# A change to a kernel

A Trainium2 kernel in Tile. Each change is traced through the code before it is run; then its result is given, and at the end why.

## The inputs

From the reference program:

~~~python
D_MODEL = 1024
BATCH = 1
SEQ = 1024
DEPTH = 1
DEC_BATCH = 1
DEC_SEQ = 256
PAST_LEN = 128
N_MIXERS = 2
CONV_WIDTH = 3
MLSTM_HEADS = 8
QK_DIM = D_MODEL // (2 * MLSTM_HEADS)
V_DIM = D_MODEL // MLSTM_HEADS
QK_W = MLSTM_HEADS * QK_DIM
MLSTM_PROJ = 2 * QK_W + 2 * D_MODEL + 4 * MLSTM_HEADS
CHUNK = 128
D_FF = -(-8 * D_MODEL // (3 * 256)) * 256
EPS = 1e-6
kernel_name = "hybrid_conv_mlstm_bidir_encoder"
_drawn_inputs = setup_inputs
def setup_inputs(seed: int = 0) -> dict:
    key = jax.random.key(seed)
    ks = jax.random.split(key, 16)
    n_conv = (DEPTH + N_MIXERS - 1) // N_MIXERS
    n_ml = DEPTH // N_MIXERS
    H = MLSTM_HEADS
    nrm = lambda k, s, scale: jax.random.normal(k, s, jnp.float32) * scale
    gb = jax.random.normal(ks[7], (n_ml, 4 * H), jnp.float32)
    gate_offset = jnp.concatenate([jnp.zeros((H,)), 3.0 * jnp.ones((H,)),
                                   jnp.zeros((H,)), 3.0 * jnp.ones((H,))]).astype(jnp.float32)
    return {
        "x_prompt": nrm(ks[0], (BATCH, SEQ, D_MODEL), 1.0),
        "x_sample": nrm(ks[1], (DEC_BATCH, DEC_SEQ, D_MODEL), 1.0),
        "norms": 1.0 + nrm(ks[2], (DEPTH, 4, D_MODEL), 0.05),
        "conv_w_in": nrm(ks[3], (n_conv, D_MODEL, 3 * D_MODEL), D_MODEL ** -0.5),
        "conv_w": nrm(ks[4], (n_conv, CONV_WIDTH, D_MODEL), CONV_WIDTH ** -0.5),
        "conv_w_out": nrm(ks[5], (n_conv, D_MODEL, D_MODEL), D_MODEL ** -0.5),
        "mlstm_w_in": nrm(ks[6], (n_ml, D_MODEL, MLSTM_PROJ), D_MODEL ** -0.5),
        "mlstm_b_gate": gate_offset + 0.3 * gb,
        "mlstm_norm": 1.0 + nrm(ks[8], (n_ml, D_MODEL), 0.05),
        "mlstm_w_out": nrm(ks[9], (n_ml, D_MODEL, D_MODEL), D_MODEL ** -0.5),
        "ffn_w_in": nrm(ks[10], (DEPTH, D_MODEL, 2 * D_FF), D_MODEL ** -0.5),
        "ffn_w_out": nrm(ks[11], (DEPTH, D_FF, D_MODEL), D_FF ** -0.5),
    }
def setup_inputs(seed=0):
    import zlib
    import numpy as np
    out = dict(_drawn_inputs(seed))
    spreads = {}
    factors = {}
    for name, (base, spread) in spreads.items():
        noise = np.random.default_rng([zlib.crc32(name.encode()), seed]).standard_normal(out[name].shape)
        drawn = base * np.exp(spread * noise) if base else spread * noise
        out[name] = __import__('jax').numpy.asarray(drawn.astype(out[name].dtype))
    for name, factor in factors.items():
        out[name] = (out[name] * factor).astype(out[name].dtype)
    return out
~~~

## The kernel

This version passes the check below.

~~~python
from contextlib import ExitStack
import concourse.bass as bass
import concourse.tile as tile
from concourse import mybir
from concourse._compat import with_exitstack
from concourse.masks import make_identity
F32 = mybir.dt.float32
F32R = mybir.dt.float32r
BF16 = mybir.dt.bfloat16
AF = mybir.ActivationFunctionType
ALU = mybir.AluOpType
P = 128
D = 1024
KD = D // P
KH = KD // 2
H = D // 2
SEQ_P, SEQ_S = 1024, 256
T = SEQ_P + SEQ_S
NT = T // P
F = 2816
KF = F // P
KP = KF // 2
EPS = 1e-6
CH = [(0, 512), (512, 512), (1024, 256)]
UNITS = [(0, 4), (1, 5), (2, 6), (3, 7), (8, 9)]
HALF = len(UNITS) * P
GROUPS = [[0]] + [[j, j + 1] for j in range(1, KP, 2)]
SLOTS = 23
@with_exitstack
def encoder_kernel(ctx: ExitStack, tc: tile.TileContext, xT, x, g0T, gB, cwT, w1, w2, w3, w4, out_p, out_s):
    nc = tc.nc
    PS = bass.MemoryType.PSUM
    const = ctx.enter_context(tc.tile_pool(name="const", bufs=1))
    tmp = ctx.enter_context(tc.tile_pool(name="tmp", bufs=3))
    mem = ctx.enter_context(tc.tile_pool(name="mem", bufs=1))
    ps = ctx.enter_context(tc.tile_pool(name="ps", bufs=8, space=PS))
    dram = ctx.enter_context(tc.tile_pool(name="dram", bufs=1, space=bass.MemoryType.DRAM))
    free = {
        "b": [f"b{i}" for i in range(SLOTS)],
        "a": [f"a{i}" for i in range(3)],
        "s": [f"s{i}" for i in range(2)],
    }
    held = {}
    def get(name, shape, dt=F32, kind="b"):
        tag = free[kind].pop(0)
        t = mem.tile([P, *shape], dt, tag=tag, name=name)
        held[id(t)] = (t, tag)
        return t
    def put(*tiles):
        for t in tiles:
            tag = held.pop(id(t))[1]
            free[tag[0]].append(tag)
    nhalf = const.tile([P, 4], F32, tag="nhalf", name="nhalf")
    nc.vector.memset(nhalf, -0.5)
    g0 = const.tile([P, KD], F32, tag="g0", name="g0")
    nc.scalar.dma_start(g0, g0T)
    warm = const.tile([P, 4], F32, tag="warm", name="warm")
    nc.scalar.activation(warm, nhalf, AF.Copy)
    cw = const.tile([P, 3, KD], F32, tag="cw", name="cw")
    ident = const.tile([P, P], F32, tag="ident", name="ident")
    make_identity(nc, ident)
    x1d = dram.tile([NT, P, D], F32, tag="x1d", name="x1d")
    actd = dram.tile([len(UNITS), KP, P, 14 * P], F32, tag="actd", name="actd")
    def f32(ap):
        return ap.bitcast(F32)
    def split(hi, lo, src):
        nc.scalar.activation(hi, src, AF.Copy)
        nc.vector.tensor_tensor(out=lo, in0=src, in1=f32(hi), op=ALU.subtract)
    def sub(out, a, b):
        nc.vector.tensor_tensor(out=out, in0=a, in1=b, op=ALU.subtract)
    def add(out, a, b):
        return nc.vector.tensor_tensor(out=out, in0=a, in1=b, op=ALU.add)
    def mul(out, a, b):
        nc.vector.tensor_tensor(out=out, in0=a, in1=b, op=ALU.mult)
    def copy(out, a):
        nc.scalar.activation(out, a, AF.Copy)
    def new_ps(name):
        return ps.tile([P, 512], F32, tag="mm", name=name)
    def new_tmp(name):
        return tmp.tile([P, 512], F32, tag="ta", name=name, bufs=6)
    def rstd(dst, sums, n, pin=lambda ins: ins):
        pin(nc.vector.tensor_scalar(out=dst, in0=sums, scalar1=1.0 / D, scalar2=EPS, op0=ALU.mult, op1=ALU.add))
        nc.gpsimd.tensor_tensor(out=dst, in0=dst, in1=nhalf[:, :n], op=ALU.pow)
    def small(n, name, dt=F32):
        return tmp.tile([P, 4], dt, tag="small", name=name, bufs=8)[:, :n]
    def sumsq(parts, name, pin=lambda ins: ins):
        acc = small(2, name)
        for h, src in enumerate(parts):
            junk = new_tmp(f"j_{name}_{h}")
            nc.scalar.activation(junk, src, AF.Square, accum_out=acc[:, h : h + 1])
        tot = small(1, name + "t")
        pin(nc.vector.tensor_tensor(out=tot, in0=acc[:, 0:1], in1=acc[:, 1:2], op=ALU.add))
        rstd(tot, tot, 1, pin)
        return tot
    def halves(ap):
        return [ap[:, :H], ap[:, H:]]
    class Feat:
        def __init__(self, name, dt=F32, kinds=None):
            self.t = {(kh, c): get(f"{name}{kh}{c}", [KH, 512], dt) for kh in (0, 1) for c in (0, 1)}
            self.t[2] = get(f"{name}2", [KD, 256], dt)
        def ap(self, c, k):
            return self.t[2][:, k] if c == 2 else self.t[k // KH, c][:, k % KH]
        def tiles(self, i):
            if i >= 8:
                return [(0, KD, self.t[2][:, :, (i - 8) * P : (i - 7) * P])]
            t0 = i % 4 * P
            return [(kh * KH, KH, self.t[kh, i // 4][:, :, t0 : t0 + P]) for kh in (0, 1)]
        def put(self):
            put(*self.t.values())
    TERMS = ((0, 0), (0, 1), (1, 0))
    xf = Feat("x")
    hf = [Feat("hh", F32R), Feat("hl", F32R)]
    ones = const.tile([P, P], F32R, tag="ones", name="ones")
    nc.scalar.activation(ones, ident, AF.Copy, scale=0.0, bias=1.0)
    UW = T + 4
    u = get("u", [UW], kind="a")
    for col in (0, SEQ_P + 1, SEQ_P + 2, UW - 1):
        nc.vector.memset(u[:, col : col + 1], 0.0)
    r1 = get("r1", [T], kind="a")
    r2 = get("r2", [T], kind="a")
    def u_off(t):
        return 1 + t if t < SEQ_P else 3 + t
    idle = new_tmp("idle")
    nc.vector.memset(idle, 0.0)
    warmup = new_ps("warmup")
    for j in range(2):
        nc.tensor.matmul(warmup, idle[:, :P], idle, start=j == 0, stop=j == 1)
    def load_x(c, k0, k1):
        t0, n = CH[c]
        src = xT[k0:k1, :, t0 : t0 + n].rearrange("k p t -> p k t")
        dst = xf.t[2] if c == 2 else xf.t[k0 // KH, c]
        nc.sync.dma_start(dst if c == 2 else dst[:, k0 % KH : (k1 - 1) % KH + 1], src)
    stage = [get(f"stage{i}", [KH, 3 * P]) for i in (0, 1)]
    wd = w1.rearrange("(s d) p (k c) -> d k p s c", s=3, k=KD)
    for k in range(KD):
        load_x(0, k, k + 1)
        nc.sync.dma_start(stage[k // KH][:, k % KH].rearrange("p (s c) -> p s c", s=3), wd[0, k])
    nc.sync.dma_start(cw, cwT)
    def split_x(c, ks=range(KD)):
        for k in ks:
            s = g0[:, k : k + 1]
            nc.scalar.activation(hf[0].ap(c, k), xf.ap(c, k), AF.Copy, scale=s)
            nc.vector.scalar_tensor_tensor(
                out=hf[1].ap(c, k), in0=xf.ap(c, k), scalar=s, in1=f32(hf[0].ap(c, k)),
                op0=ALU.mult, op1=ALU.subtract,
            )
    rx = {}
    def sumsq_x(c):
        n = CH[c][1]
        rx[c] = small(n // P, f"rx{c}")
        for i2 in range(n // P // 2):
            rows = get(f"rows{c}_{i2}", [2, D])
            for h in range(2):
                i = 2 * i2 + h
                nc.sync.dma_start(rows[:, h], x[CH[c][0] // P + i])
                nc.scalar.activation(rows[:, h], rows[:, h], AF.Square, accum_out=rx[c][:, i : i + 1])
            put(rows)
    def stats(c):
        t0, n = CH[c]
        rstd(rx[c], rx[c], n // P)
        r = [small(n // P, f"r{p}{c}", F32R) for p in "hl"]
        split(*r, rx[c])
        bc = new_ps(f"bc{c}")
        dg = get(f"dg{c}", [2, n], F32R)
        for j in range(2):
            for i in range(n // P):
                nc.vector.tensor_scalar(
                    out=dg[:, j, i * P : (i + 1) * P], in0=ident, scalar1=f32(r[j][:, i : i + 1]),
                    scalar2=None, op0=ALU.mult,
                )
            nc.tensor.matmul(bc[:, :n], ones, dg[:, j], start=j == 0, stop=j == 1)
        put(dg)
        copy(r1[:, t0 : t0 + n], bc[:, :n])
        nc.scalar.activation(r2[:, t0 : t0 + n], bc[:, :n], AF.Square)
    pt, tb, cs = {}, {}, {}
    wt, raw = {}, {}
    ORDER = [("w1", s * KD + d) for d in range(KD) for s in (1, 2, 0)] + [("w2", k) for k in range(KD)]
    N1 = 3 * KD
    srcs = {"w1": w1, "w2": w2}
    def load_w(n):
        if n < len(ORDER) and n not in raw and n not in wt:
            kind, a = ORDER[n]
            raw[n] = get(f"{kind}r{n}", [D], kind="s")
            nc.sync.dma_start(raw[n], srcs[kind][a])
    def ensure_w(n):
        if n < len(ORDER) and n not in wt:
            load_w(n)
            wt[n] = get(f"{ORDER[n][0]}s{n}", [2, D], F32R)
            split(wt[n][:, 0], wt[n][:, 1], raw[n])
            put(raw.pop(n))
            load_w(n + 1)
    def mm1(n, chunks):
        s, d = (1, 2, 0)[n % 3], n // 3
        for c in chunks:
            pt[s, c] = new_ps(f"p{s}{d}_{c}")
        for k in range(KD):
            sl = slice(k * P, (k + 1) * P)
            for j, (w, part) in enumerate(TERMS):
                for c in chunks:
                    nc.tensor.matmul(
                        pt[s, c][:, : CH[c][1]], wt[n][:, w, sl], hf[part].ap(c, k),
                        start=k == 0 and j == 0, stop=k == KD - 1 and j == 2,
                    )
    def evac_c(d, c):
        t0, n = CH[c]
        cs[c] = new_tmp(f"cs{d}_{c}")
        mul(cs[c][:, :n], pt[1, c][:, :n], r2[:, t0 : t0 + n])
    def evac_v(d, c):
        t0, n = CH[c]
        uo = u_off(t0)
        mul(u[:, uo : uo + n], cs[c][:, :n], pt[2, c][:, :n])
    def conv(d, c):
        t0, n = CH[c]
        uo = u_off(t0) - 1
        tb[c] = new_tmp(f"tb{d}_{c}")
        t = tb[c][:, :n]
        nc.scalar.activation(t, u[:, uo : uo + n], AF.Copy, scale=cw[:, 0, d : d + 1])
        for j in (1, 2):
            nc.vector.scalar_tensor_tensor(
                out=t, in0=u[:, uo + j : uo + j + n], scalar=cw[:, j, d : d + 1], in1=t,
                op0=ALU.mult, op1=ALU.add,
            )
        mul(t, t, r1[:, t0 : t0 + n])
    def evac_b(d, c):
        n = CH[c][1]
        mul(zf.ap(c, d), tb[c][:, :n], pt[0, c][:, :n])
    for s in (1, 2, 0):
        pt[s, 0] = new_ps(f"p{s}0_0")
    for i in range(3):
        wt[i] = get(f"w1s{i}", [2, D], F32R)
    for k in range(KD):
        split_x(0, [k])
        for i in range(3):
            sl = slice(k * P, (k + 1) * P)
            src = (1, 2, 0)[i] * P
            split(wt[i][:, 0, sl], wt[i][:, 1, sl], stage[k // KH][:, k % KH, src : src + P])
        for i, s in enumerate((1, 2, 0)):
            sl = slice(k * P, (k + 1) * P)
            for j, (w, part) in enumerate(TERMS):
                nc.tensor.matmul(
                    pt[s, 0], wt[i][:, w, sl], hf[part].ap(0, k),
                    start=k == 0 and j == 0, stop=k == KD - 1 and j == 2,
                )
    put(*stage)
    load_x(1, 0, 4)
    load_x(1, 4, 8)
    split_x(1)
    sumsq_x(0)
    load_x(2, 0, 8)
    mm1(0, [1])
    split_x(2)
    xf.put()
    zf = Feat("z")
    mm1(1, [1])
    stats(0)
    evac_c(0, 0)
    evac_v(0, 0)
    sumsq_x(1)
    mm1(2, [1])
    sumsq_x(2)
    mm1(0, [2])
    mm1(1, [2])
    stats(1)
    evac_c(0, 1)
    evac_v(0, 1)
    conv(0, 0)
    evac_b(0, 0)
    put(wt.pop(0), wt.pop(1))
    ensure_w(3)
    mm1(2, [2])
    put(wt.pop(2))
    stats(2)
    evac_c(0, 2)
    evac_v(0, 2)
    ensure_w(4)
    for c in (1, 2):
        conv(0, c)
        evac_b(0, c)
    for n in range(3, N1):
        s, d = (1, 2, 0)[n % 3], n // 3
        ensure_w(n + 2)
        mm1(n, range(3))
        put(wt.pop(n))
        for c in range(3):
            {1: evac_c, 2: evac_v, 0: evac_b}[s](d, c)
        if s == 2:
            for c in range(3):
                conv(d, c)
    put(u, r1, r2)
    hf[0].put()
    hf[1].put()
    for k in range(KD):
        ensure_w(N1 + k)
    w2t = [wt.pop(N1 + k) for k in range(KD)]
    gb = get("gb", [2, D])
    for i in (0, 1):
        nc.sync.dma_start(gb[:, i], gB[i].partition_broadcast(P))
    ar = {(kh, c): get(f"ar{kh}{c}", [KH, 512]) for kh in (0, 1) for c in (0, 1)}
    hs = [get(f"hs{p}", [KD, 256], F32R) for p in "hl"]
    hts, mx, zs = {}, {}, {}
    def transposes(i):
        for q in range(2):
            o = new_ps(f"tr{i}_{q}")
            for k in range(4):
                nc.tensor.transpose(
                    o[:, k * P : (k + 1) * P], hts[i][:, (4 * q + k) * P : (4 * q + k + 1) * P], ident
                )
            ov = o.rearrange("p (k t) -> p k t", k=4)
            if i < 8:
                t0 = i % 4 * P
                dst = ar[q, i // 4][:, :, t0 : t0 + P]
                if q:
                    nc.vector.tensor_copy(dst, ov)
                else:
                    copy(dst, ov)
            else:
                t0 = (i - 8) * P
                split(*(h[:, 4 * q : 4 * q + 4, t0 : t0 + P] for h in hs), ov)
        put(hts.pop(i))
    def split_z(i):
        zs[i] = get(f"zs{i}", [2, KD, P], F32R)
        for k0, n, src in zf.tiles(i):
            split(zs[i][:, 0, k0 : k0 + n], zs[i][:, 1, k0 : k0 + n], src)
    def mm2(*tiles, ks=range(KD)):
        for i in tiles:
            if i not in mx:
                mx[i] = [new_ps(f"mx{i}_{h}") for h in range(2)]
        for k in ks:
            for i in tiles:
                for j, (w, part) in enumerate(TERMS):
                    for h in range(2):
                        nc.tensor.matmul(
                            mx[i][h], zs[i][:, part, k], w2t[k][:, w, h * H : (h + 1) * H],
                            start=k == 0 and j == 0, stop=k == KD - 1 and j == 2,
                        )
    def after_mm2(i):
        put(zs.pop(i))
        xt = xts.pop(i)
        o = mx.pop(i)
        r = sumsq(o, f"n1_{i}")
        x1 = get(f"x1_{i}", [D], kind="a")
        for h in range(2):
            sl = slice(h * H, (h + 1) * H)
            nc.vector.scalar_tensor_tensor(
                out=x1[:, sl], in0=o[h], scalar=r, in1=gb[:, 0, sl], op0=ALU.mult, op1=ALU.mult
            )
        add(x1, x1, xt)
        put(xt)
        nc.sync.dma_start(x1d[i], x1)
        r = sumsq(halves(x1), f"n2_{i}")
        hts[i] = get(f"ht{i}", [D], kind="s")
        nc.vector.scalar_tensor_tensor(out=hts[i], in0=x1, scalar=r, in1=gb[:, 1], op0=ALU.mult, op1=ALU.mult)
        put(x1)
    ORDER2 = [i for uu in UNITS for i in uu]
    xts = {}
    def load_xt(i):
        xts[i] = get(f"xt{i}", [D], kind="a")
        nc.sync.dma_start(xts[i], x[i])
    raw3, tr3, t3 = {}, {}, {}
    seen = set()
    def load_w3(f):
        if f < KF:
            raw3[f] = get(f"w3r{f}", [4, 512])
            nc.sync.dma_start(raw3[f][:, 0:4:3], w3[f].rearrange("p (b c) -> p b c", b=2))
            nc.sync.dma_start(raw3[f][:, 1:3], w3[KF + f].rearrange("p (b c) -> p b c", b=2))
    def sums(tr, rw):
        sub(tr[:, 0:2], rw[:, 1:3], rw[:, 0:2])
        sub(tr[:, 2], rw[:, 2], tr[:, 0])
        sub(tr[:, 3], rw[:, 3], tr[:, 2])
    def make(f, what):
        if f >= KF:
            return
        if what == "sums":
            tr3[f] = get(f"w3t{f}", [4, 512])
            sums(tr3[f], raw3[f])
            return
        src = {"g": lambda: raw3[f][:, 0:4:3], "u": lambda: raw3[f][:, 1:3],
               "t13": lambda: tr3[f][:, 0:2], "t24": lambda: tr3[f][:, 2:4]}[what]()
        t = get(f"w3{what}{f}", [2, 2, 512], F32R)
        split(t[:, 0], t[:, 1], src)
        t3[what, f] = t
        seen.add((what, f))
        if what == "u":
            put(raw3.pop(f))
        if what in ("t13", "t24") and {("t13", f), ("t24", f)} <= seen:
            put(tr3.pop(f))
    cb = {}
    def make_c(name, src):
        cb[name] = [get(f"{name}{p}", [KH, 512], F32R) for p in "hl"]
        for k in (0, 2):
            split(cb[name][0][:, k : k + 2], cb[name][1][:, k : k + 2], src[:, k : k + 2])
    def product(out, stat, mov, first, last, n=512):
        for k in range(KH):
            for j, (w, part) in enumerate(TERMS):
                nc.tensor.matmul(
                    out[:, :n], stat(w, k), mov(part, k),
                    start=first and k == 0 and j == 0, stop=last and k == KH - 1 and j == 2,
                    skip_group_check=not first and n == 512,
                )
    load_xt(ORDER2[0])
    load_xt(ORDER2[1])
    split_z(ORDER2[0])
    split_z(ORDER2[1])
    for n, i in enumerate(ORDER2):
        last = n == NT - 1
        if n == 0:
            mm2(i, ORDER2[1])
        elif n > 1:
            mm2(i, ks=range(KH))
            if last:
                put(*w2t[:KH])
            transposes(ORDER2[n - 2])
            mm2(i, ks=range(KH, KD))
        if last:
            put(*w2t[KH:])
        after_mm2(i)
        if n and not last:
            split_z(ORDER2[n + 1])
            load_xt(ORDER2[n + 1])
        if n == 6:
            put(*(zf.t[kh, c] for kh in (0, 1) for c in (0, 1)))
            load_w3(0)
            make(0, "g")
        if n == 8:
            put(zf.t[2])
            make_c("a11", ar[0, 0])
            make(0, "sums")
    a11, a12, a21, a22 = ar[0, 0], ar[1, 0], ar[0, 1], ar[1, 1]
    make_c("a12", a12)
    s3 = get("s3", [KH, 512])
    sub(s3, a11, a21)
    add(a21, a21, a22)
    sub(a11, a21, a11)
    make(0, "t24")
    make_c("s2", a11)
    make(0, "t13")
    make_c("s1", a21)
    make_c("s3", s3)
    put(s3, a21)
    transposes(ORDER2[-2])
    transposes(ORDER2[-1])
    put(gb)
    make_c("a22", a22)
    make(0, "u")
    sub(a12, a12, a11)
    make_c("s4", a12)
    put(a11, a12, a22)
    act = {}
    def spill(j):
        a, b = act.pop(2 * j), act.pop(2 * j + 1)
        a11, a21, a12, a22 = a[:, 0], a[:, 1], b[:, 0], b[:, 1]
        def part(c, src):
            st = get(f"st{j}_{c}", [2, HALF], F32R, kind="s")
            split(st[:, 0], st[:, 1], src)
            for p in range(2):
                nc.sync.dma_start(
                    actd[:, j, :, (2 * c + p) * P : (2 * c + p + 1) * P].rearrange("u p t -> p u t"),
                    f32(st[:, p]).rearrange("p (u t) -> p u t", t=P),
                )
            put(st)
        part(A11, a11)
        part(A12, a12)
        part(A22, a22)
        add(a21, a21, a22)
        part(S1, a21)
        sub(a11, a21, a11)
        part(S2, a11)
        sub(a22, a22, a11)
        part(S3, a22)
        sub(a12, a12, a11)
        part(S4, a12)
        put(a, b)
    def ffn_in(f):
        def W(what, b):
            return lambda w, k: t3[what, f][:, w, b, k * P : (k + 1) * P]
        def C(name):
            return lambda part, k: cb[name][part][:, k]
        def S(k0):
            return lambda part, k: hs[part][:, k0 + k]
        def done(what, *names):
            if what:
                put(t3.pop((what, f)))
            if f == KF - 1:
                for name in names:
                    put(*cb.pop(name))
                while 0 not in made and free["b"]:
                    step()
        late = f == 0
        X, Y, Z = (new_ps(f"{q}{f}") for q in "xyz")
        SG, SU = (new_ps(f"{q}{f}") for q in ("sg", "su"))
        c11, c12, c22, g2 = (new_tmp(f"{q}{f}") for q in ("c11_", "c12_", "c22_", "g2_"))
        a = get(f"act{f}", [2, HALF], kind="a")
        act[f] = a
        product(X, W("g", 0), C("a11"), True, True)
        copy(c11, X)
        if not late:
            product(SG, W("g", 0), S(0), True, False, 256)
        done(None, "a11")
        product(Y, W("g", 1), C("a12"), True, True)
        add(c11, c11, Y)
        nc.scalar.activation(c11, c11, AF.Silu)
        if not late:
            product(SG, W("g", 1), S(KH), False, True, 256)
            done("g", "a12")
            make(f + 1, "g")
        load_w3(f + 2 if f else 1)
        if f:
            make(f + 1, "sums")
        product(X, W("t24", 0), C("s2"), False, True)
        done(None, "s2")
        copy(c12, X)
        product(Z, W("t13", 0), C("s1"), True, True)
        product(X, W("t13", 1), C("s3"), False, True)
        copy(c22, X)
        add(c22, c22, Z)
        done("t13", "s1", "s3")
        if f:
            make(f + 1, "t13")
            product(SU, W("u", 0), S(0), True, False, 256)
        product(X, W("t24", 1), C("a22"), False, True)
        done("t24", "a22")
        nc.scalar.activation(g2, X, AF.Silu)
        mul(a[:, 1, :512], g2, c22)
        if f:
            make(f + 1, "t24")
            product(SU, W("u", 1), S(KH), False, True, 256)
        else:
            make(1, "g")
            make(1, "sums")
        product(Z, W("u", 1), C("s4"), False, True)
        add(c12, c12, Z)
        mul(a[:, 0, :512], c11, c12)
        if late:
            for o, what in ((SG, "g"), (SU, "u")):
                for b in (0, 1):
                    product(o, W(what, b), S(b * KH), b == 0, b == 1, 256)
            done("g")
            make(1, "t24")
            load_w3(2)
        done("u", "s4")
        if late:
            make(1, "t13")
        make(f + 1, "u")
        gs = new_tmp(f"gs{f}")
        nc.scalar.activation(gs[:, :256], SG[:, :256], AF.Silu)
        mul(
            a[:, :, 512:HALF],
            gs[:, :256].rearrange("p (h t) -> p h t", h=2),
            SU[:, :256].rearrange("p (h t) -> p h t", h=2),
        )
        if f % 2:
            spill(f // 2)
    A11, A12, A22, S1, S2, S3, S4 = range(7)
    t4 = {}
    def w4_steps():
        for gi, grp in enumerate(GROUPS):
            rws, trs = {}, {}
            for j in grp:
                yield "b"
                rw = rws[j] = get(f"w4r{j}", [4, 512])
                nc.sync.dma_start(rw[:, 0:2], w4[2 * j].rearrange("p (b c) -> p b c", b=2))
                nc.sync.dma_start(rw[:, 2], w4[2 * j + 1][:, H:])
                nc.sync.dma_start(rw[:, 3], w4[2 * j + 1][:, :H])
                kind = "b" if gi == 0 else "as"[gi % 2 == 0]
                yield kind
                t = t4["b11", j] = get(f"w4b11_{j}", [2, 512], F32R, kind=kind)
                split(t[:, 0], t[:, 1], rw[:, 0])
            for j in grp:
                yield "b"
                tr = get(f"w4t{j}", [4, 512])
                sums(tr, rws[j])
                for what, b in (("t13", 0), ("t24", 2)):
                    yield "b"
                    t = t4[what, j] = get(f"w4{what}_{j}", [2, 2, 512], F32R)
                    split(t[:, 0], t[:, 1], tr[:, b : b + 2])
                put(tr)
            for j in grp:
                yield "b"
                t = t4["b22", j] = get(f"w4b22_{j}", [2, 2, 512], F32R)
                split(t[:, 0], t[:, 1], rws[j][:, 2:4])
                put(rws[j])
                made.add(j)
    made = set()
    w4_gen = w4_steps()
    w4_next = [next(w4_gen)]
    STREAM = [(gi, ui) for gi in range(len(GROUPS)) for ui in range(len(UNITS))]
    ut = {}
    asked = [0]
    def load_units(upto):
        while asked[0] < min(upto, len(STREAM)) and len(free["b"]) >= len(GROUPS[STREAM[asked[0]][0]]):
            gi, ui = STREAM[asked[0]]
            for j in GROUPS[gi]:
                t = ut[asked[0], j] = get(f"ut{ui}_{j}", [7, 2, P], F32R)
                nc.sync.dma_start(f32(t), actd[ui, j].rearrange("p (c h t) -> p c h t", c=7, h=2))
            asked[0] += 1
    def step():
        w4_next[0] = next(w4_gen, None)
    def pump(keep=0, reach=0):
        while w4_next[0] and len(free[w4_next[0]]) > (keep if w4_next[0] == "b" else 0):
            step()
    ys = {}
    def unit_products(n):
        gi, ui = STREAM[n]
        grp = GROUPS[gi]
        first, last = gi == 0, gi == len(GROUPS) - 1
        i0, i1 = UNITS[ui]
        bank = {}
        def run(q, c, what, b, start, dst, cols, copies):
            if start:
                bank[q] = new_ps(f"{q}o{gi}_{ui}")
            for jn, j in enumerate(grp):
                w = t4[what, j]
                for m, (wp, ap) in enumerate(TERMS):
                    nc.tensor.matmul(
                        bank[q], ut[n, j][:, c, ap], w[:, wp] if what == "b11" else w[:, wp, b],
                        start=start and jn == 0 and m == 0, stop=jn == len(grp) - 1 and m == 2,
                        skip_group_check=not start,
                    )
            y = ys[dst][:, cols * H : (cols + 1) * H]
            if first and copies:
                copy(y, bank[q])
            else:
                add(y, y, bank[q])
        def free_t(what):
            if ui == len(UNITS) - 1:
                for j in grp:
                    put(t4.pop((what, j)))
        yield run("x", A11, "b11", 0, True, i0, 0, True)
        free_t("b11")
        yield run("z", S1, "t13", 0, True, i1, 1, True)
        yield run("x", S2, "t24", 0, False, i0, 1, True)
        yield run("z", S4, "b22", 0, False, i0, 1, False)
        yield run("y", A12, "b22", 1, True, i0, 0, False)
        free_t("b22")
        yield run("x", S3, "t13", 1, False, i1, 1, False)
        free_t("t13")
        yield run("x", A22, "t24", 1, False, i1, 0, True)
        free_t("t24")
        for j in grp:
            put(ut.pop((n, j)))
        if last:
            finish(ui)
    tail = {}
    def finish(ui):
        for i in UNITS[ui]:
            r = sumsq(halves(ys[i]), f"n3_{i}")
            y = ys[i]
            nc.vector.scalar_tensor_tensor(
                out=y, in0=y, scalar=r, in1=tail["g3"], op0=ALU.mult, op1=ALU.mult
            )
            nc.gpsimd.tensor_tensor(out=y, in0=y, in1=tail[i], op=ALU.add)
            nc.sync.dma_start(out_p[i] if i < 8 else out_s[i - 8], y)
    def load_x1(ui):
        if "g3" not in tail:
            tail["g3"] = get("g3", [D])
            nc.sync.dma_start(tail["g3"], gB[2].partition_broadcast(P))
        t = get(f"x1l{ui}", [2, D])
        for h, i in enumerate(UNITS[ui]):
            tail[i] = t[:, h]
            nc.sync.dma_start(tail[i], x1d[i])
    for f in range(KF):
        ffn_in(f)
    for ui, (i0, i1) in enumerate(UNITS):
        yt = get(f"y{ui}", [2, D])
        ys[i0], ys[i1] = yt[:, 0], yt[:, 1]
    before = None
    for n, (gi, ui) in enumerate(STREAM):
        load_units(n + 1)
        while not made.issuperset(GROUPS[gi]):
            step()
        if gi == len(GROUPS) - 1:
            load_x1(ui)
        cur = unit_products(n)
        for slot in range(6):
            if slot == 2 and before:
                for _ in before:
                    pass
                load_units(n + 2)
                pump(4)
            next(cur)
            if slot:
                load_units(n + 2)
                pump(2)
        before = cur
    for _ in before:
        pass
def kernel(
    x_prompt, x_sample, norms, conv_w_in, conv_w, conv_w_out,
    mlstm_w_in, mlstm_b_gate, mlstm_norm, mlstm_w_out, ffn_w_in, ffn_w_out,
):
    import numpy as np
    import concourse.bacc as bacc
    from concourse.bass_utils import run_bass_kernel_spmd
    a = np.ascontiguousarray
    def tiled(w, nm):
        return a(np.asarray(w).reshape(KD, P, nm, P).transpose(2, 1, 0, 3).reshape(nm, P, D))
    x = np.concatenate([np.asarray(x_prompt)[0], np.asarray(x_sample)[0]], axis=0)
    nr = np.asarray(norms)[0]
    ins = {
        "xT": a(x.T.reshape(KD, P, T)),
        "x": a(x.reshape(NT, P, D)),
        "g0T": a(nr[0].reshape(KD, P).T),
        "gB": a(nr[1:4]),
        "cwT": a(np.asarray(conv_w)[0].reshape(3, KD, P).transpose(2, 0, 1)),
        "w1": tiled(conv_w_in[0], 3 * KD),
        "w2": a(np.asarray(conv_w_out)[0].reshape(KD, P, D)),
        "w3": tiled(ffn_w_in[0], 2 * KF),
        "w4": a(np.asarray(ffn_w_out)[0].reshape(KF, P, D)),
    }
    outs = {"out_p": (SEQ_P // P, P, D), "out_s": (SEQ_S // P, P, D)}
    nc = bacc.Bacc("TRN2", target_bir_lowering=False, num_devices=1, dynamic_dma_scratch_size=1024)
    args = [nc.dram_tensor(k, v.shape, F32, kind="ExternalInput").ap() for k, v in ins.items()]
    args += [nc.dram_tensor(k, s, F32, kind="ExternalOutput").ap() for k, s in outs.items()]
    with tile.TileContext(nc) as tc:
        encoder_kernel(tc, *args)
    r = run_bass_kernel_spmd(nc, [ins], core_ids=[0])
    got = r.results[0]
    return (
        got["out_p"].reshape(1, SEQ_P, D),
        got["out_s"].reshape(1, SEQ_S, D),
    )
~~~

## The check

Each version is built for the chip and then run in the instruction-level simulator with its race detector on. The run must end, and the outputs must be finite and agree with the reference within bounds. A version can fail by a data race, a semaphore race, a deadlock, NaN or inf, wrong values, a read of memory that it has not written, or a refusal by the build. The simulator fills memory that was never written with NaN and refuses most reads of bytes that still belong to an earlier tile. Tile gives a tile its slot at its first write; tiles of one tag take their slots in the order in which the code first writes them, while other ready work may be reordered; a deadlock over slots is found when the kernel is built.

## Change 1, to the kernel above

~~~diff
--- before.py
+++ after.py
@@ -112,7 +112,7 @@
     hf = [Feat("hh", F32R), Feat("hl", F32R)]
     ones = const.tile([P, P], F32R, tag="ones", name="ones")
     nc.scalar.activation(ones, ident, AF.Copy, scale=0.0, bias=1.0)
-    UW = T + 4
+    UW = T + 16
     u = get("u", [UW], kind="a")
     for col in (0, SEQ_P + 1, SEQ_P + 2, UW - 1):
         nc.vector.memset(u[:, col : col + 1], 0.0)
~~~

### Trace

1. The diff has one hunk with one line: `UW = T + 4` becomes `UW = T + 16`. With `T = 1280`, UW goes from 1284 to 1296. It touches:
   - the shape of `u` (kind "a", first tag `a0`), so the slot size of that tag;
   - the last column in the memset loop, `UW - 1`, which goes from 1283 to 1295.

   No PSUM bank, DMA shape or other tile uses UW.

2. Space. Bytes per partition before the change:
   - 23 "b" slots of 8192 (`[4, 512]` F32) are 188416.
   - `a0` at 1284 * 4 = 5136, padded to a multiple of 32, is 5152.
   - `a1` and `a2` at 5120 are 10240.
   - Two "s" slots, largest user `st` `[2, HALF]` = 5120, are 10240.
   - "ta" is 6 * 2048 = 12288. "small" is 8 * 32 = 256.
   - Constants: nhalf 32, g0 32, warm 32, cw 96, ident 512, ones 512, which is 1216.

   The sum is 227808. The Trainium skill's SBUF page gives 224 KiB active, 229376 bytes. Less the scratch of 1024 that the code asks for, 228352 remain. After the change `a0` is 1296 * 4 = 5184, already a multiple of 32, and the sum is 227840. That leaves 512 bytes, so the allocation still fits by this count.

3. Who writes `u`? The loop `for col in (0, SEQ_P + 1, SEQ_P + 2, UW - 1)` now clears columns 0, 1025, 1026 and 1295. `evac_v` writes `u[:, uo : uo + n]` with `uo = u_off(t0)`:
   - c = 0: u_off(0) = 1, columns 1 to 512.
   - c = 1: u_off(512) = 513, columns 513 to 1024.
   - c = 2: u_off(1024) = 1027 and n = 256, columns 1027 to 1282.

   The written set is therefore 0 to 1282 and 1295. Columns 1283 to 1294 have no writer. Later trips of d write the same ranges, so the set never grows.

4. Does anything read 1283 to 1294? `conv` takes `uo = u_off(t0) - 1` and reads `u[:, uo + j : uo + j + n]` for j = 0, 1, 2.
   - c = 0: uo = 0, reads 0 to 511, 1 to 512 and 2 to 513. Column 513 belongs to chunk 1, and `evac_v(0, 1)` stands before `conv(0, 0)`. Covered.
   - c = 1: uo = 512, and j = 2 reads 514 to 1025. Column 1025 is cleared. Covered.
   - c = 2: uo = 1026. j = 0 reads 1026 to 1281, j = 1 reads 1027 to 1282, and j = 2 reads 1028 to 1283.

   Column 1283 is the right pad of the sample sequence, and it is read without a writer. The old loop cleared exactly this column, since 1284 - 1 = 1283. The new one clears 1295, which no tap reaches.

5. Could column 1283 hold bytes from something earlier? `get` pops `a0` first for kind "a", and `u` is its first tile: `r1` and `r2` take `a1` and `a2`, and the later users (`xt`, `x1`, `act`, `w4b11`) come after `put(u, r1, r2)`. The pool `mem` has its own slot for each tag. No earlier tile owned those bytes and nothing wrote them, so they hold the never-written fill, NaN, in all 128 partitions.

6. What follows from the read? `conv(0, 2)` runs `scalar_tensor_tensor` with `in0=u[:, 1028:1284]`, a multiply by `cw[:, 2, 0:1]` and an add. NaN times any weight is NaN, so the last column of `tb[2]` is NaN. `mul(t, t, r1...)` keeps it, and `evac_b` puts it in `zf` for the last sample token. It would reach that token's row of `out_s`. The read itself comes first, on every schedule.

7. Later users of `a0`: `act` `[2, HALF]` is 5120 bytes, `x1` and `xt` 4096, `w4b11` `[2, 512]` 4096. All fit the larger slot, and none reads past its own shape. This closes on `t = mem.tile([P, *shape], dt, tag=tag, name=name)`, where each view has its own shape.

8. Ordering and legality. The memset at column 1295 is a one-column F32 Vector write inside the tile, which ends at 1296. No queue, semaphore or bank changes, and `put(u, r1, r2)` still stands after the last conv. No race or slot cycle comes from this line.

9. Weighing. The certain fault is the j = 2 tap of `conv(0, 2)` reading column 1283 of `u`, which nothing writes. NaN in `tb[2]` and the output is its consequence, and is the other label the same event could carry. The space count leaves room, so a build refusal is unlikely. The forecast is a failure by a read of never-written memory.

Verdict before the run: it reads memory that it has not written, or goes out of bounds (chance of passing: 2 in 100).

### Result

The version read memory that it had not written, or went out of bounds.

~~~text
RuntimeError: Attempt to read data for sbuf tensor u_100 (id: 27) accessed memory that's partially uninitialized
~~~

## Trying a fix

Steps 4 and 5 found this fault. The message's partially uninitialized tensor `u_100` is `u`, and the read is the j = 2 tap of `conv(0, 2)` at column 1283. The repair must clear the column right after the sample's last, `u_off(T)`, whatever `UW` is, instead of `UW - 1`.

~~~diff
--- before.py
+++ after.py
@@ -115,5 +115,5 @@
     UW = T + 16
     u = get("u", [UW], kind="a")
-    for col in (0, SEQ_P + 1, SEQ_P + 2, UW - 1):
+    for col in (0, SEQ_P + 1, SEQ_P + 2, T + 3):
         nc.vector.memset(u[:, col : col + 1], 0.0)
     r1 = get("r1", [T], kind="a")
~~~

`T + 3` is 1283, so columns 0 to 1283 all have a writer, and no tap reads beyond 1283. The wider `u` stays; columns 1284 to 1295 are neither written nor read. The memset count is unchanged. By step 2's count 512 bytes remain, and the failing version had already been built and run. Little risk is left beyond a fault that the first one hid. Chance of passing: 96 in 100.

The patched version passed the check.

The run confirms that the patched version builds and meets no unwritten read or wrong value; it was not run on a chip. The patch cures the fault, since the zero pad is again at the column that the last tap reads. It adds no ordering, and it keeps the wider `u`, whose columns from 1284 on serve nothing. No other printed line uses `UW` to place a pad.

## Why change 1 failed

The rule comes from the stated check: a version can fail by a read of memory that it has not written, and the j = 2 tap of `conv(0, 2)` reads column 1283 of `u`, which nothing has written. In the passing kernel the memset loop protected the tap, because `UW = T + 4` made `UW - 1` the pad column.

A chip would be harmed too, by the code: the last sample token would convolve whatever SBUF held in place of the zero pad, and be right only if that happened to be zero. Not run.

The trace in hindsight. The forecast was right. Steps 3, 4 and 5 decided it, and they hold: the written set, the range of the last tap and the absence of an earlier owner of the bytes. The result settles that the build accepted the space, as step 2 counted, and that the read of `u` is met before any NaN in an output. The spread described in step 6 was not seen, because the run stopped at the read. The pass of the patched version bears out the reading.

To carry over. When a padded buffer is resized and its pad is addressed from the end, such as `UW - 1`, recompute the pad's column and compare it with the last column that the furthest tap reads.
